# A change to a kernel

A Trainium2 kernel in raw Bass. Each change is traced through the code before it is run; then its result is given, and at the end why.

## The inputs

From the reference program:

~~~python
D_MODEL = 2048
BATCH = 1
SEQ = 256
DEPTH = 2
CHUNK = 64
EPS = 1e-6
M_HEADS = 8
M_DV = D_MODEL // 2 // M_HEADS
M_DK = M_DV // 2
M_CONV = 4
G_HEADS = 4
G_DV = D_MODEL // 2 // G_HEADS
G_DK = G_DV // 2
G_RANK = 16
G_TAU = 16.0
S5_GROUP = 16
S5_GROUPS = D_MODEL // S5_GROUP
S5_STATE = 64
D_FF = ((8 * D_MODEL) // 3 + 127) // 128 * 128
FFN_CONV = 3
M_QK = M_HEADS * M_DK
M_V = M_HEADS * M_DV
G_QK = G_HEADS * G_DK
G_V = G_HEADS * G_DV
SPLITS = (M_QK, M_QK, M_V, M_V, M_HEADS, M_HEADS, G_QK, G_QK, G_V, G_V, G_RANK)
SPLIT_IDX = tuple(np.cumsum(SPLITS)[:-1].tolist())
IN_WIDTH = sum(SPLITS)
MIX_WIDTH = M_V + G_V
N_EVEN = (DEPTH + 1) // 2
N_ODD = DEPTH // 2
kernel_name = "hybrid_mlstm_gla_s5_streaming_encoder"
~~~

The reference program's inputs, by name, type and shape:

~~~text
x: float32 [1, 256, 2048]
norm_mix: float32 [2, 2048]
norm_ffn: float32 [2, 2048]
ffn_w_up: float32 [2, 2048, 11008]
ffn_conv_w: float32 [2, 3, 11008]
ffn_conv_b: float32 [2, 11008]
ffn_w_down: float32 [2, 5504, 2048]
norm_final: float32 [2048]
w_in: float32 [1, 2048, 6176]
m_conv_w: float32 [1, 4, 1024]
m_conv_b: float32 [1, 1024]
m_b_igate: float32 [1, 8]
m_b_fgate: float32 [1, 8]
m_head_norm: float32 [1, 1024]
g_w_gate: float32 [1, 16, 512]
g_b_gate: float32 [1, 512]
g_head_norm: float32 [1, 1024]
w_out: float32 [1, 2048, 2048]
s5_lambda_re: float32 [1, 128, 64]
s5_lambda_im: float32 [1, 128, 64]
s5_log_dt: float32 [1, 128]
s5_b_re: float32 [1, 128, 64, 16]
s5_b_im: float32 [1, 128, 64, 16]
s5_c_re: float32 [1, 128, 16, 64]
s5_c_im: float32 [1, 128, 16, 64]
s5_d: float32 [1, 2048]
s5_w_glu: float32 [1, 2048, 2048]
s5_b_glu: float32 [1, 2048]
~~~

## The kernel

This version passes the check below. Parts that the changes do not touch are left out, as marked.

~~~python
import math
from contextlib import ExitStack, contextmanager
import concourse.bass as bass
from concourse import mybir
P = 128
D = 2048
L = 256
KT = D // P
FF = ((8 * D) // 3 + P - 1) // P * P
FT = FF // P
EPS = 1e-6
M_HEADS, M_DV, M_DK = 8, 128, 64
G_HEADS, G_DV, G_DK, G_RANK, G_TAU = 4, 256, 128, 16, 16.0
HEADS = M_HEADS + G_HEADS
G_ROW = 32
ROWS = G_ROW + HEADS
S5_P, S5_N = 16, 64
S5_G = D // S5_P
PAIRS = S5_G // 2
T5 = 4
C5 = L // T5
MID = C5 // 2
SLOTS = 4
Y_PARTS = [(0, 4), (4, 8), (8, 12), (12, 14), (14, 16)]
BT = 8
# ... lines 26 to 31 stand in the diff
IN_TILES = 49
B_IN, B_OUT = 0, 2 * IN_TILES
B_UP0 = B_OUT + 2 * KT
B_DN0 = B_UP0 + 4 * FT
B_GLU = B_DN0 + 6 * KT
B_UP1 = B_GLU + 2 * KT
B_DN1 = B_UP1 + 4 * FT
B_END = B_DN1 + 6 * KT
V_GROUPS, V_BLOCKS = 4, 8
Q_OUT = IN_TILES - KT
Q_UP0 = Q_OUT + KT
Q_DN0 = Q_UP0 + 2 * FT
Q_GLU = Q_DN0 + KT
Q_UP1 = Q_GLU + KT
Q_DN1 = Q_UP1 + 2 * FT
N_UP0 = Q_OUT - 1
N_GLU = N_UP0 + 2 * FT
N_UP1 = N_GLU + KT
COLS = {}
_at = 0
for _name, _n in (("g_mix0", KT), ("g_ffn0", KT), ("g_mix1", KT), ("g_ffn1", KT), ("g_final", KT),
                  ("up0", FT * 8), ("up1", FT * 8), ("mconv", 8 * 5), ("b_i", 1), ("b_f", 1),
                  ("b_g", G_HEADS), ("g_mhead", M_HEADS), ("g_ghead", 2 * G_HEADS), ("s5_d", KT),
                  ("b_glu", KT), ("gqk_scale", 2 * G_HEADS),
                  ("inv_dv", 1), ("eps_row", 1), ("one", 1), ("eps", 1)):
    COLS[_name] = _at
    _at += _n
NCOLS = _at
class Chain:
    def __init__(self, eng, sem):
# ... lines 62 to 67 left out
    def loop(self, start, end, per):
        n0 = self.n
        with self.eng.Fori(start, end) as i:
            self.off = per * (i - start)
            yield i
            assert self.n - n0 == per, f"{self.n - n0} steps in the body"
        self.n, self.off = n0 + per * (end - start), 0
def hybrid_encoder(nc, t, out):
    f32, f32r, i32, u32 = mybir.dt.float32, mybir.dt.float32r, mybir.dt.int32, mybir.dt.uint32
    ACT, ALU = mybir.ActivationFunctionType, mybir.AluOpType
    V, A, G, TE = nc.vector, nc.scalar, nc.gpsimd, nc.tensor
    MUL, ADD, SUB, MAX, MIN = ALU.mult, ALU.add, ALU.subtract, ALU.max, ALU.min
    ctx = ExitStack()
    with ctx:
# ... lines 82 to 88 left out
        s5_rot = nc.dram_tensor("s5_rot", [KT, P, 2, 4 * C5], f32, kind="Internal").ap()
        u_dram = nc.dram_tensor("u_dram", [KT // 2, P, T5 * 2 * C5], f32, kind="Internal").ap()
# ... lines 91 to 95 left out
        with ExitStack() as phase:
# ... lines 97 to 104 left out
            us = ph("us", [P, T5, KT, C5])
# ... lines 106 to 143 left out
        with ExitStack() as phase:
            aa = ph("aa", [P, FT, 2, L], f32r)
            ah, al = aa[:, :, 0, :], aa[:, :, 1, :]
        with ExitStack() as phase:
            pad = ph("pad", [P, ROT_FREE, 2, L])
            rot_c = ph("rot_c", [P, PAIRS, C5])
            rot_s = ph("rot_s", [P, PAIRS, C5])
            rot_t = ph("rot_t", [P, 2, PAIRS * C5 // 2])
        with ExitStack() as phase:
            uu = ph("uu", [P, 4, 4, 4, C5])
            p_op = ph("p_op", [P, SLOTS, 4 * 2, S5_N])
            rot = ph("rot", [P, SLOTS, 2, 4, C5])
            t_op = ph("t_op", [P, SLOTS, 4, T5 * S5_P])
            c_op = ph("c_op", [P, SLOTS, 2 * 4, T5 * S5_P])
            qq = ph("qq", [P, 2, 2, 4, C5])
            yg = ph("yg", [P, 4, 4, 4, C5])
        x_up = (xx, aa[:, XA:XA + KT, :, :])
# ... lines 161 to 190 left out
        rr5 = rstd[:, 0:C5]
# ... lines 192 to 224 left out
        rot_new, rot_whole, rot_out = sem("rot_new"), sem("rot_whole"), sem("rot_out")
# ... lines 226 to 247 left out
        def act_split(a, b0, n, i, js):
            for j in js:
                s, first, per = place(b0, n, j)
                a.wait_ge(raw_full[s], 16 * first + 16 * per * i)
                if b0 + j >= RING or not isinstance(i, int):
                    a.wait_ge(block_used, b0 + j - RING + 1 + n * i)
                A.activation(hi[:, s, :], raw[:, s, :], ACT.Copy).then_inc(hi_done, 1)
        def dve_split(v, b0, n, i, js):
            for j in js:
                s, _, _ = place(b0, n, j)
                v.wait_ge(hi_done, b0 + j + 1 + n * i)
                V.tensor_tensor(lo[:, s, :], raw[:, s, :], hi[:, s, :].bitcast(f32),
                                SUB).then_inc(lo_done, 1)
        def pe_tile(p, b0, n, i, j0, q, q_i, blocks, x2, ready, step=None):
            bank = acc[q % 2]
            if q >= 2 or not isinstance(q_i, int):
# ... lines 264 to 282 left out
        def low_half(a, q, used, **kw):
            a.wait_ge(block_used, used)
            A.activation(lowt[:, q % 2, :], acc[q % 2][:, L:], ACT.Copy, **kw).then_inc(low_done, 1)
# ... lines 286 to 288 left out
        def pool_squares(g, chain, n, q0, new=tile_read):
# ... lines 290 to 309 left out
        def act_norm(a, n):
            a.wait_ge(norm_sum, n)
            A.activation(root_t[:, :], pb[5][:, 0:L // P], ACT.Sqrt, bias=col("eps"),
                         scale=1.0 / D).then_inc(norm_root, 1)
# ... lines 314 to 331 left out
        def gain_high(a, layer, k, done, value):
            a.wait_ge(done, value)
            A.activation(xh_of(layer)[:, bass.ds(k, 1), :], h[:, bass.ds(k, 1), :], ACT.Copy,
                         scale=par[:, bass.ds(COLS[f"g_ffn{layer}"] + k, 1)]).then_inc(xh_new, 1)
        def gain_low(v, layer, k):
            v.wait_ge(xh_new, KT // 2 + layer * KT + k + 1)
            V.scalar_tensor_tensor(xl_of(layer)[:, bass.ds(k, 1), :], h[:, bass.ds(k, 1), :],
                                   par[:, bass.ds(COLS[f"g_ffn{layer}"] + k, 1)],
                                   xh_of(layer)[:, bass.ds(k, 1), :].bitcast(f32), MUL, SUB).then_inc(xl_new, 1)
        def ut_pair(g):
            return ut[:, g // 2 % 2, g % 2 * 2:g % 2 * 2 + 2, :]
        def dve_scaled(v, n, gain, between=None):
            for g in range(KT // 2):
                if g >= 4:
                    v.wait_ge(xl_new, 8 * (n - 1) + g - 3)
                for k in range(2):
                    last = V.scalar_tensor_tensor(ut_pair(g)[:, k, :], h[:, 2 * g + k, :], col(gain, 2 * g + k),
# ... lines 349 to 359 left out
        def act_high(a, n):
            for g in range(KT // 2):
                a.wait_ge(u_new, 8 * (n - 1) + g + 1)
                A.activation(xh[:, 2 * g:2 * g + 2, :], ut_pair(g), ACT.Copy).then_inc(xh_new, 1)
        block = ctx.enter_context(nc.Block())
        @block.sync
        def _(sp):
# ... lines 367 to 371 left out
            def fetch(b0, n, i, j, src, width):
                s, _, _ = place(b0, n, j)
                if b0 + j >= RING or not isinstance(i, int):
                    sp.wait_ge(lo_done, b0 + j - RING + 1 + n * i)
                sp.dma_start(raw[:, s, 0:width], src).then_inc(raw_full[s], 16)
            def fetch_columns(name, b0, blocks, base=0):
# ... lines 378 to 380 left out
                with sp.Fori(1, blocks // 4) as i:
                    for j in range(4):
                        fetch(b0, 4, i, j, w[base + 4 * i + j, :, :], BW)
            def fetch_down(name, b0, before=None, start=0):
                w = t[name]
                def pair(i):
                    for m in range(2):
                        first = isinstance(i, int) and i == 0 and m == 0
                        if before is not None and not first:
                            before(i, m)
                        k = 0
                        for j, nk in enumerate(DOWN_BLOCKS):
                            fetch(b0, 12, i, 6 * m + j, w[2 * i + m, :, k * P:(k + nk) * P], nk * P)
                            k += nk
                            if before is not None and first and j == RING - 1:
# ... lines 396 to 398 left out
                with sp.Fori(start, KT // 2) as i:
                    pair(i)
            def load_bc(i, s):
                kt = 2 * i + s
                if isinstance(i, int):
# ... lines 404 to 407 left out
                for part, name in enumerate(("s5_b", "s5_c")):
                    sp.dma_start(bc_in[:, s, part, :, :, :].rearrange("p m a n -> p (m a n)"),
                                 t[name][:, bass.ds(kt * 4 * 2 * S5_P, 4 * 2 * S5_P)]).then_inc(bc_full[s], 16)
# ... lines 411 to 415 left out
            fetch_down("down0", B_DN0, before=load_bc, start=1)
# ... lines 417 to 429 left out
            def load_rot(kt):
# ... lines 431 to 433 left out
                sp.dma_start(rot[:, s, :, :, :].rearrange("p a m c -> p a (m c)"),
                             s5_rot[kt, :, :, :]).then_inc(rot_full[s], 16)
# ... lines 436 to 473 left out
            with sp.Fori(1, KT // 2) as i:
# ... lines 475 to 483 left out
        def _(g):
# ... lines 485 to 518 left out
            for part in TWO_PI:
                chain(G.tensor_scalar(z(12), z(1), -part, None, MUL))
# ... lines 521 to 593 left out
            def turns(n, m0, m1):
# ... lines 595 to 597 left out
                gr, gi = (rho[:, 0, part, pr].unsqueeze(2).broadcast_to([P, m1 - m0, n]) for part in range(2))
                c, s = rot_c[:, pr, MID:MID + n], rot_s[:, pr, MID:MID + n]
# ... lines 600 to 603 left out
                G.tensor_tensor(rot_c[:, pr, MID + n:MID + 2 * n], w[:, 0], w[:, 1], SUB)
                return G.tensor_tensor(rot_s[:, pr, MID + n:MID + 2 * n], w[:, 2], w[:, 3], ADD)
# ... lines 606 to 613 left out
            G.memset(rot_c[:, :, MID], 1.0)
            G.memset(rot_s[:, :, MID], 0.0)
            for part, x in enumerate((rot_c, rot_s)):
                G.tensor_scalar(x[:, :, MID + 1], rho[:, 1, part, :], 1.0, None, MUL)
                ins = G.tensor_scalar(rho[:, 0, part, :], rho[:, 1, part, :], 1.0, None, MUL)
# ... lines 619 to 622 left out
            for i in range(KT - 1):
# ... lines 624 to 637 left out
                if i == 3:
                    next_unit()
                    G.tensor_scalar(rot_c[:, :, 0], rho[:, 0, 0, :], 1.0, None, MUL)
                    G.tensor_scalar(rot_s[:, :, 0], rho[:, 0, 1, :], -1.0, None, MUL).then_inc(rot_new, 1)
            g.wait_ge(block_used, B_DN0)
# ... lines 643 to 649 left out
            def input_powers(kt):
# ... lines 651 to 657 left out
                fr, fi = (coef[:, part, pairs].unsqueeze(2).broadcast_to([P, 4, S5_P]) for part in range(2))
# ... lines 659 to 664 left out
                for part in range(2):
                    for d in range(2):
                        ins = G.tensor_tensor(
                            pq_pt[:, d], bbar[:, s, :, d, :].unsqueeze(3).broadcast_to([P, 4, S5_P, T5]),
                            pow_in[:, pairs, :, (part + d) % 2].unsqueeze(2).broadcast_to([P, 4, S5_P, T5]), MUL)
                    chain(ins)
                    o = pt[:, s, :, part, :].rearrange("p m (c r) -> p m c r", c=S5_P)
                    ins = G.tensor_tensor(o, pq_pt[:, 0], pq_pt[:, 1], ADD if part else SUB)
                    if part == 0:
# ... lines 674 to 695 left out
            for kt in range(KT):
# ... lines 697 to 700 left out
                for a in range(2):
                    ins = G.tensor_tensor(xo[o][:, 2 * a:2 * a + 2, :, 1:], qq[:, o, :, :, 0:C5 - 1],
                                          rot[:, s, a, :, 0:C5 - 1].unsqueeze(1).broadcast_to([P, 2, 4, C5 - 1]), MUL)
# ... lines 704 to 708 left out
        def _(a):
            chain = Chain(a, act_chain)
            for q in range(4):
                a.wait_ge(x_in[q], 16)
                A.activation(x_sq[:, q, :, :], h[:, 4 * q:4 * q + 4, :], ACT.Square).then_inc(sq_new, 1)
            act_split(a, B_IN, 4, 0, range(LEAD))
# ... lines 715 to 717 left out
            act_split(a, B_IN, 4, 0, range(LEAD, 2 * LEAD))
            act_split(a, B_IN + 4, 4, 0, range(2))
            low_half(a, 1, B_IN + 4, scale=col("gqk_scale", 0))
            act_split(a, B_IN + 4, 4, 0, range(2, 4))
            a.wait_ge(neg2_new, 1)
            A.activation(xk[:, 0, :, :], xk[:, 0, :, :], ACT.Exp)
            chain(A.activation(rows[:, 2, :], rows[:, 2, :], ACT.Exp))
            A.activation(xk[:, 0, :, :], xk[:, 0, :, :], ACT.Ln, bias=col("one"))
            A.activation(rows[:, 2, :], rows[:, 2, :], ACT.Ln, bias=col("one", n=M_HEADS)).then_inc(ln_done, 1)
            low_half(a, 2, B_IN + 6, scale=col("gqk_scale", 1))
            with a.Fori(1, 4) as i:
                for m in range(2):
                    act_split(a, B_IN + 4, 4, i, range(2 * m, 2 * m + 2))
                    low_half(a, 1 + m, B_IN + 4 + 2 * m + 4 * i,
                             scale=par[:, bass.ds(COLS["gqk_scale"] + 2 * i + m, 1)])
            def tanh_of_conv(i, m):
                a.wait_ge(conv_new, 1 + m + 2 * i)
                A.activation(th[:, m, :], cg[:, :], ACT.Tanh, scale=0.5).then_inc(tanh_done, 1)
            def conv_tile(i, m):
                act_split(a, B_IN + 20, 4, i, range(2 * m, 2 * m + 2))
                if m == 1:
                    tanh_of_conv(i, 0)
                elif not isinstance(i, int):
# ... lines 741 to 744 left out
            with a.Fori(1, 4) as i:
# ... lines 746 to 749 left out
            A.activation(exp_m, rows[:, 4, :], ACT.Exp, scale=-2.0).then_inc(em_new, 1)
            for i in range(8):
                act_split(a, B_IN + 36, 4, i, range(2))
                a.wait_ge(gla_x, i + 1)
                A.activation(xk[:, i % 2, :, :], xk[:, i % 2, :, :], ACT.Exp,
                             scale=1.0 / G_TAU).then_inc(gla_e, 1)
                act_split(a, B_IN + 36, 4, i, range(2, 4))
                if i % 2 == 1:
                    g = i // 2
                    a.wait_ge(block_used, B_IN + 34 + V_BLOCKS * (g + 1))
                    A.activation(vals[:, 1, 4 * P * g:4 * P * (g + 1)], (pb[5] if g % 2 == 0 else acc[1])[:, :],
                                 ACT.Copy).then_inc(v_copied, 1)
            def numerators(m):
                a.wait_ge(num_done, m + 1)
                if m < M_HEADS:
                    if m >= 1:
                        a.wait_ge(rows_done, m)
                    A.activation(nt[:, m, :], pb[4][:, 0:L], ACT.Copy)
                    A.activation(sq[:, 0:L], pb[4][:, 0:L], ACT.Square).then_inc(num_read, 1)
                else:
# ... lines 770 to 772 left out
                    A.activation(nt[:, x:x + 2, :], bank[:, :].rearrange("p (a b) -> p a b", a=2), ACT.Copy)
                    A.activation(tab[:, m % 2, :], bank[:, :], ACT.Square).then_inc(num_read, 1)
            for k in range(16):
                b = B_IN + 68 + 2 * k
                act_split(a, b, 4, 0, range(2))
                if 0 <= k - 5 < M_HEADS:
                    numerators(k - 5)
                if k == 13:
                    a.wait_ge(rows_done, M_HEADS)
                    A.activation(dd, pb[5][0:M_HEADS, 0:L], ACT.Square).then_inc(dd_square, 1)
                    numerators(M_HEADS)
                    numerators(M_HEADS + 1)
                if k >= 14:
                    numerators(M_HEADS + k - 12)
                if k == 15:
                    a.wait_ge(dd_new, 1)
                    A.activation(rss, rss, ACT.Sqrt, bias=col("eps_row", n=ROWS),
                                 scale=col("inv_dv", n=ROWS)).then_inc(root_rows, 1)
                m = k - 3
                if 0 <= m < M_HEADS:
                    a.wait_ge(xe_new, m + 1)
                    A.activation(xe[:, m % 2, :, :], xe[:, m % 2, :, :], ACT.Exp).then_inc(e_new, 1)
                low_half(a, 17 + k, b)
                if k >= 2:
                    a.wait_ge(gate_new, k - 1)
                a.wait_ge(tile_read, 18 + k)
                A.activation(th[:, k % 2, :], sumt[:, (17 + k) % 2, :], ACT.Tanh,
                             scale=0.5).then_inc(tanh_done, 1)
            def mix_high(q):
                a.wait_ge(mix_new, 2 * q + 2)
                A.activation(ah[:, 4 * q:4 * q + 4, :], nt[:, 4 * q:4 * q + 4, :], ACT.Copy).then_inc(mixh_new, 1)
            a.wait_ge(block_used, B_OUT)
            mix_high(0)
            mix_high(1)
            act_split(a, B_OUT + LEAD, 4, 0, range(1))
            mix_high(2)
            mix_high(3)
            act_split(a, B_OUT + LEAD, 4, 0, range(1, 4))
            gain_high(a, 0, 0, tile_read, Q_OUT + 1)
            def out_pair(i):
                act_split(a, B_OUT + LEAD, 4, i, range(2))
# ... lines 814 to 826 stand in the diff
                act_split(a, b_up + LEAD, 4, 0, range(1, 2))
                act_norm(a, n)
                act_split(a, b_up + LEAD, 4, 0, range(2, 3))
                def first_tap(i, m, o):
                    a.wait_ge(scaled_new, 2 * layer * FT + 1 + m + 2 * i)
                    if not isinstance(i, int) or i > 0:
                        a.wait_ge(a_new, layer * FT + i)
                    base = COLS[f"up{layer}"] + 8 * i + 4 * m
                    A.activation(o[:, :], sumt[:, (q_up + m) % 2, :], ACT.Identity,
                                 scale=par[:, bass.ds(base + 2, 1)],
                                 bias=par[:, bass.ds(base + 3, 1)]).then_inc(tap_new, 1)
                def high(i, to, at):
                    a.wait_ge(a_new, layer * FT + i + 1)
                    A.activation(to[:, bass.ds(i - at, 1), 0, :], th[:, 1:2, :], ACT.Copy).then_inc(ah_new, 1)
                def up_pair(i, to, at, last=False):
# ... lines 842 to 849 stand in the diff
                    if not last:
                        act_split(a, b_up + LEAD + 3, 4, i, range(2, 3))
                    first_tap(i, 1, cv)
                    if not last:
                        act_split(a, b_up + LEAD + 3, 4, i, range(3, 4))
# ... lines 855 to 869 stand in the diff
                else:
                    with a.Fori(1, XA) as i:
                        up_pair(i, aa, 0)
                    with a.Fori(XA, XA + KT) as i:
                        up_pair(i, xx, XA)
                    with a.Fori(XA + KT, FT - 1) as i:
                        up_pair(i, aa, 0)
                up_pair(FT - 1, aa, 0, last=True)
# ... lines 878 to 886 stand in the diff
                    A.activation(sqt_root[:, 0:C5], pb[5][:, 0:C5], ACT.Sqrt, bias=col("eps"),
                                 scale=1.0 / D).then_inc(norm_root, 1)
                    store_c(KT // 2 - 1, 1)
# ... lines 890 to 897 stand in the diff
                a.dma_start(s5_c[kt, :, :], cp[:, s, :, :, :].rearrange("p a m n -> p (a m n)")
                            ).then_inc(s5_dma_c[s], 16)
            def gained(i, s):
                kt = 2 * i + s
                a.wait_ge(tile_read, Q_DN0 + 1 + kt)
                A.activation(us[:, :, bass.ds(kt, 1), :].squeeze(2),
                             h[:, bass.ds(kt, 1), :].squeeze(1).rearrange("p (c j) -> p j c", j=T5), ACT.Copy,
                             scale=par[:, bass.ds(COLS["g_mix1"] + kt, 1)]).then_inc(us_new, 1)
            def store_u(i):
                a.wait_ge(us_new, 2 * i + 2)
                if not (isinstance(i, int) and i == 0):
                    a.wait_ge(u_out, 16 * i)
                a.dma_start(u_dram[i, :, :].rearrange("p (j n) -> p j n", j=T5),
                            us[:, :, bass.ds(2 * i, 2), :].rearrange("p j k c -> p j (k c)")).then_inc(u_out, 16)
# ... lines 912 to 918 stand in the diff
                    ins = A.activation(bd[r, s, :, :, S5_P * two:S5_P * (two + 1)], bbar[r, s, :, :, :], ACT.Copy)
                ins.then_inc(s5_bd_new, 1)
            def store_p_t(i, s):
                kt = 2 * i + s
                a.wait_ge(s5_kt_turned, kt + 1)
                if not (isinstance(i, int) and kt == 0):
                    a.wait_ge(s5_dma_p, 32 * kt)
                    a.wait_ge(s5_dma_t, 16 * kt)
                A.activation(pt_t.rearrange("p (w m n) -> p m w n", w=2, m=4),
                             pb[0][:, :].rearrange("p (m w n) -> p m w n", m=4, w=2), ACT.Copy)
                k = pb[2][:, 0:S5_P * T5].rearrange("p (c r) -> p c r", r=T5)
                for j in range(T5):
                    ins = A.activation(k_win[:, j, :, j:T5], k[:, :, 0:T5 - j], ACT.Copy)
                ins.then_inc(s5_p_out, 1)
                a.wait_ge(s5_p_out, kt + 1)
                half = 4 * S5_N
                for part in range(2):
                    a.dma_start(s5_p[kt, :, half * part:half * (part + 1)].rearrange("(w x) n -> x w n", w=2),
                                pt_t[S5_N * part:S5_N * (part + 1), :].rearrange("x (w n) -> x w n", w=2)
# ... lines 938 to 955 stand in the diff
            def steps_of(kt):
                if kt >= 2:
                    a.wait_ge(q_new, kt - 1)
                A.activation(rdat[:, kt % 2, :, 1:], r_step[:, 4 * kt:4 * kt + 4].unsqueeze(2).broadcast_to(
                    [P, 4, C5 - 1]), ACT.Copy).then_inc(r_new, 1)
            def gelu(x):
                a.wait_ge(y_done, 2 * x + 2)
                A.activation(yg[:, x // 2, :, x % 2 * 2:x % 2 * 2 + 2, :],
                             pb[x % 2][:, :].rearrange("p (m k c) -> p m k c", m=4, k=2),
                             ACT.Gelu_apprx_tanh).then_inc(yg_pair, 1)
            def move_y(x):
                k0, k1 = Y_PARTS[x]
                a.wait_ge(yg_pair, k1 // 2)
                for m in range(4):
                    a.dma_start(ych[2 * S5_P * m:2 * S5_P * (m + 1), k0 // 4, :, k0 % 4:k0 % 4 + k1 - k0, :]
                                .rearrange("p j k c -> p j (k c)"),
                                yg[:, k0 // 4, m, k0 % 4:k0 % 4 + k1 - k0, :].rearrange("p k c -> p (k c)")
                                ).then_inc(ys_in[x], 16)
            def gelu_high(x):
                k0, k1 = Y_PARTS[x]
                a.wait_ge(ys_in[x], 64)
                A.activation(tiles(xh, k0, k1), ych[:, k0 // 4, :, k0 % 4:k0 % 4 + k1 - k0, :], ACT.Copy).then_inc(glh_new, 1)
            def gate(i, m):
                low_half(a, Q_GLU + m, B_GLU + 2 * m + 2 + 8 * i)
                a.wait_ge(tile_read, Q_GLU + 1 + m + 4 * i)
                A.activation(th[:, m % 2, :], sumt[:, (Q_GLU + m) % 2, :], ACT.Tanh, scale=0.5,
                             bias=hb_glu[:, bass.ds(4 * i + m, 1)]).then_inc(tanh_done, 1)
            a.wait_ge(x_zero, 1)
            steps_of(0)
            steps_of(1)
            for kt in range(KT + 2):
# ... lines 987 to 999 left out
                if kt == 15:
                    gelu_high(2)
                    act_split(a, B_GLU + LEAD, 8, 0, range(0, 2))
# ... lines 1003 to 1005 left out
            def glu_tile(i, m):
                act_split(a, B_GLU + LEAD, 8, i, range(2 * m, 2 * m + 1))
                gain_high(a, 1, 4 * i + m - 1, glu_new, 4 * i + m)
                act_split(a, B_GLU + LEAD, 8, i, range(2 * m + 1, 2 * m + 2))
# ... lines 1010 to 1012 left out
            with a.Fori(1, KT // 4) as i:
# ... lines 1014 to 1018 left out
        def _(v):
# ... lines 1020 to 1025 left out
            for part in LN2:
                chain(V.scalar_tensor_tensor(z(0), z(1), -part, z(0), MUL, ADD))
# ... lines 1028 to 1038 left out
            dve_split(v, B_IN, 4, 0, range(1))
# ... lines 1040 to 1049 left out
            dve_scaled(v, 1, "g_mix0", lambda: dve_split(v, B_IN, 4, 0, range(1, LEAD)))
            dve_split(v, B_IN, 4, 0, range(LEAD, 2 * LEAD))
# ... lines 1052 to 1055 left out
            dve_split(v, B_IN + 4, 4, 0, range(2))
            def gqk_tile(i, m):
                v.wait_ge(low_done, 1 + m + 2 * i)
                V.scalar_tensor_tensor(gqk[:, bass.ds(2 * i + m, 1), :].squeeze(1), acc[(1 + m) % 2][:, 0:L],
                                       par[:, bass.ds(COLS["gqk_scale"] + 2 * i + m, 1)],
# ... lines 1061 to 1069 left out
            dve_split(v, B_IN + 4, 4, 0, range(2, 4))
            gqk_tile(0, 1)
            with v.Fori(1, 4) as i:
                for m in range(2):
                    dve_split(v, B_IN + 4, 4, i, range(2 * m, 2 * m + 2))
                    gqk_tile(i, m)
            def conv(q, low, used, o, base, taps):
# ... lines 1077 to 1079 left out
                chain(V.tensor_scalar(o[:, :], x, par[:, bass.ds(base + taps - 1, 1)],
                                      par[:, bass.ds(base + taps, 1)], MUL, ADD))
                for d in range(1, taps):
                    ins = V.scalar_tensor_tensor(o[:, d:L], x[:, 0:L - d],
                                                 par[:, bass.ds(base + taps - 1 - d, 1)], o[:, d:L],
# ... lines 1085 to 1088 left out
            def silu(i, m):
                v.wait_ge(tanh_done, 1 + m + 2 * i)
                chain(V.scalar_tensor_tensor(mqk[:, bass.ds(2 * i + m, 1), :], th[:, m:m + 1, :], 1.0,
                                             cgv[:, 0:1, :], ADD, MUL))
            def conv_tile(i, m, split=True):
                if split:
                    dve_split(v, B_IN + 20, 4, i, range(2 * m, 2 * m + 2))
                if m == 1:
                    silu(i, 0)
                elif not isinstance(i, int):
                    silu(i - 1, 1)
                conv(9 + m, 9 + m + 2 * i, 10 + m + 2 * i, cg, COLS["mconv"] + 5 * (2 * i + m), 4)
            dve_split(v, B_IN + 20, 4, 0, range(2))
# ... lines 1102 to 1108 left out
            dve_split(v, B_IN + 20, 4, 0, range(2, 3))
            conv_tile(0, 0, False)
            dve_split(v, B_IN + 20, 4, 0, range(3, 4))
# ... lines 1112 to 1117 left out
            with chain.loop(1, 4, 2 * 4) as i:
# ... lines 1119 to 1151 left out
            for i in range(8):
                dve_split(v, B_IN + 36, 4, i, range(2))
# ... lines 1154 to 1158 left out
                dve_split(v, B_IN + 36, 4, i, range(2, 4))
# ... lines 1160 to 1198 left out
            for k in range(16):
                dve_split(v, B_IN + 68 + 2 * k, 4, 0, range(2))
# ... lines 1201 to 1241 left out
            dve_split(v, B_OUT + LEAD, 4, 0, range(1))
# ... lines 1243 to 1246 left out
            dve_split(v, B_OUT + LEAD, 4, 0, range(1, 2))
# ... lines 1248 to 1253 left out
            dve_split(v, B_OUT + LEAD, 4, 0, range(2, 4))
            gain_low(v, 0, 0)
            residual_tile(0, 1, Q_OUT, B_OUT + 4)
            with chain.loop(1, KT // 2, 2) as i:
                for m in range(2):
                    dve_split(v, B_OUT + LEAD, 4, i, range(2 * m, 2 * m + 2))
                    gain_low(v, 0, 2 * i + m - 1)
                    residual_tile(i, m, Q_OUT, B_OUT + 2 * m + 2 + 4 * i)
            def ffn(b_up, b_dn, q_up, q_dn, n, layer):
                dve_last_square(v, *((tile_read, Q_OUT + KT) if layer == 0 else (glu_new, KT)))
                dve_split(v, b_up + LEAD, 4, 0, range(0, 1))
                gain_low(v, layer, KT - 1)
                dve_split(v, b_up + LEAD, 4, 0, range(1, 2))
                dve_diag(v, chain, n)
                dve_split(v, b_up + LEAD, 4, 0, range(2, 3))
                n_up = (N_UP0, N_UP1)[layer]
                def whole(i, m):
                    joined(v, q_up + m, n_up + 1 + m + 2 * i).then_inc(tile_read, 1)
                def scale(i, m):
                    v.wait_ge(tile_read, q_up + 1 + m + 2 * i)
                    x = sumt[:, (q_up + m) % 2, :]
                    V.tensor_tensor(x, x, pb[5][:, L:], MUL).then_inc(scaled_new, 1)
                def taps(i, m, o):
                    v.wait_ge(tap_new, 2 * layer * FT + 1 + m + 2 * i)
                    x, base = sumt[:, (q_up + m) % 2, :], COLS[f"up{layer}"] + 8 * i + 4 * m
                    for d in (1, 2):
                        ins = V.scalar_tensor_tensor(o[:, d:L], x[:, 0:L - d], par[:, bass.ds(base + 2 - d, 1)],
                                                     o[:, d:L], MUL, ADD)
                        if d == 1:
                            chain(ins)
                    ins.then_inc(conv_new, 1)
                def product(i):
                    v.wait_ge(conv_new, 8 + 2 * layer * FT + 2 + 2 * i)
                    v.wait_ge(tanh_done, 24 + layer * (FT + KT) + 1 + i)
                    V.tensor_tensor(th[:, 1, :], th[:, 0, :], cv[:, :], MUL).then_inc(a_new, 1)
                def low(i, to, at):
                    v.wait_ge(ah_new, layer * FT + 1 + i)
                    V.tensor_tensor(to[:, bass.ds(i - at, 1), 1, :], th[:, 1:2, :],
                                    to[:, bass.ds(i - at, 1), 0, :].bitcast(f32), SUB).then_inc(al_new, 1)
                def up_pair(i, to, at, last=False):
                    whole(i, 0)
                    if isinstance(i, int) and i == 0:
                        dve_split(v, b_up + LEAD + 3, 4, i, range(0, 1))
                        dve_spread(v, n)
                        scale(i, 0)
                    else:
# ... lines 1300 to 1307 stand in the diff
                        dve_split(v, b_up + LEAD + 3, 4, i, range(2, 3))
                    taps(i, 1, cv)
                    product(i)
                    if not last:
                        dve_split(v, b_up + LEAD + 3, 4, i, range(3, 4))
                    low(i, to, at)
                up_pair(0, aa, 0)
                if layer == 0:
                    with chain.loop(1, FT - 1, 2) as i:
                        up_pair(i, aa, 0)
                else:
                    with chain.loop(1, XA, 2) as i:
                        up_pair(i, aa, 0)
                    with chain.loop(XA, XA + KT, 2) as i:
                        up_pair(i, xx, XA)
                    with chain.loop(XA + KT, FT - 1, 2) as i:
                        up_pair(i, aa, 0)
                up_pair(FT - 1, aa, 0, last=True)
# ... lines 1326 to 1342 stand in the diff
                for d, (x, y) in enumerate(((cr, 2 * part), (ci, 1 - part))):
                    last = V.tensor_tensor(
                        pq_cp[:, d], x.unsqueeze(3).broadcast_to([P, 4, S5_P, T5]),
                        powers[:, bass.ds(4 * kt, 4), 0:T5, y].unsqueeze(2).broadcast_to([P, 4, S5_P, T5]), MUL)
                last.then_inc(s5_cq_new, 1)
            def output_sum(i, s, part):
                o = cp[:, s, part, :, :].rearrange("p m (c r) -> p m c r", c=S5_P)
# ... lines 1350 to 1372 stand in the diff
            V.tensor_scalar(hb_glu[:, :], par[:, COLS["b_glu"]:COLS["b_glu"] + KT], 0.5, None, MUL)
            V.memset(lowt[:, :, :].rearrange("p s (m c) -> p (s m) c", c=C5)[:, :, 0], 0.0).then_inc(x_zero, 1)
            v.wait_ge(norm_root, 3)
            chain(V.reciprocal(rr5, sqt_root[:, 0:C5]))
            def scaled(q, k0, k1):
                for x in range(2 * q + k0 // 2, 2 * q + k1 // 2):
                    v.wait_ge(u_in[x], 16)
                x = uu[:, q, :, k0:k1, :]
                V.tensor_tensor(x, x, rr5.unsqueeze(1).unsqueeze(1).broadcast_to([P, 4, k1 - k0, C5]),
                                MUL).then_inc(uk_new, 1)
            def rotate_in(kt):
                s, o = kt % SLOTS, kt % 2
                v.wait_ge(x_done, kt + 1)
                v.wait_ge(rot_full[s], 16 * (kt // SLOTS) + 16)
                if kt >= 2:
                    v.wait_ge(q_new, kt - 1)
                x = states[(kt + 1) % 3][:, :].rearrange("p (a m c) -> p a m c", a=2, m=4)
                for a, to in enumerate((by_cos[o], by_sin[o])):
                    ins = V.tensor_tensor(to, x, rot[:, s, a, :, :].unsqueeze(1).broadcast_to([P, 2, 4, C5]), MUL)
                ins.then_inc(x_read, 1)
            def turned(kt):
                o = kt % 2
                v.wait_ge(x_read, kt + 1)
                V.tensor_tensor(by_sin[o][:, 1], by_cos[o][:, 0], by_sin[o][:, 1], ADD)
                V.tensor_tensor(by_sin[o][:, 0], by_cos[o][:, 1], by_sin[o][:, 0], SUB).then_inc(in_new, 1)
            def scan(kt):
                o = kt % 2
                v.wait_ge(in_new, kt + 1)
                v.wait_ge(r_new, kt + 1)
                if kt >= 2:
                    v.wait_ge(xo_new, kt - 1)
                for part in range(2):
                    ins = V.tensor_tensor_scan(qq[:, o, part, :, :].rearrange("p m c -> p (m c)"),
                                               rdat[:, o, :, :].rearrange("p m c -> p (m c)"),
                                               by_sin[o][:, 1 - part].rearrange("p m c -> p (m c)"), 0.0, MUL, ADD)
# ... lines 1408 to 1413 left out
            def gated(i, m):
                joined(v, Q_GLU + m, N_GLU + 1 + m + 4 * i).then_inc(tile_read, 1)
                v.wait_ge(tanh_done, 24 + FT + 1 + m + 4 * i)
                chain(V.scalar_tensor_tensor(cg[:, :].rearrange("p (j c) -> p j c", j=T5),
                                             th[:, m % 2, :].rearrange("p (j c) -> p j c", j=T5), 1.0,
                                             ych[:, bass.ds(i, 1), :, m, :].squeeze(1), ADD, MUL))
                hv = h[:, bass.ds(4 * i + m, 1), :].squeeze(1).rearrange("p (c j) -> p j c", j=T5)
# ... lines 1421 to 1437 left out
            dve_split(v, B_GLU + LEAD, 8, 0, range(0, 2))
# ... lines 1439 to 1441 left out
            def glu_tile(i, m):
                dve_split(v, B_GLU + LEAD, 8, i, range(2 * m, 2 * m + 1))
                gain_low(v, 1, 4 * i + m - 1)
                dve_split(v, B_GLU + LEAD, 8, i, range(2 * m + 1, 2 * m + 2))
# ... lines 1446 to 1448 left out
            with chain.loop(1, KT // 4, 4) as i:
# ... lines 1450 to 1459 left out
        def _(p):
# ... lines 1461 to 1469 left out
            xx_at, aa_at = (lambda k: xx[:, k, :, :]), (lambda k: aa[:, k, :, :])
            up_at = (xx_at, lambda k: x_up[1][:, k, :, :])
            down_at = (aa_at, lambda k: xx[:, k - XA, :, :] if XA <= k < XA + KT else aa[:, k, :, :])
# ... lines 1473 to 1482 left out
            def pairs_of_tiles(b0, q0, n, x2, ready, start=0):
                with p.Fori(start, n) as i:
# ... lines 1485 to 1495 left out
            def value_blocks(g, js):
                banks = pb[4:6] if g % 2 == 0 else acc
                if js[0] == 0:
# ... lines 1499 to 1503 left out
                for j in js:
# ... lines 1505 to 1631 left out
            def out_part(m, j):
# ... lines 1633 to 1637 left out
                for x in range(BT):
# ... lines 1639 to 1641 left out
                    if k == 0:
                        TE.matmul(bank[:, :], hi[:, s, w], aa[:, k, :, :], start=True, stop=False)
                        last = TE.matmul(bank[:, L:], lo[:, s, w], aa[:, k, 0, :], start=False, stop=False)
                    else:
                        TE.matmul(bank[:, L:], lo[:, s, w], aa[:, k, 0, :], start=False, stop=False)
                        last = TE.matmul(bank[:, :], hi[:, s, w], aa[:, k, :, :], start=False, stop=k == KT - 1)
# ... lines 1648 to 1653 left out
            def ffn(b_up, b_dn, q_up, q_dn, n, layer):
# ... lines 1655 to 1662 left out
                pe_tile(p, b_up, 4, 0, 0, q_up, 0, two, up_at[layer], always, first_rows)
                pe_tile(p, b_up, 4, 0, 2, q_up + 1, 0, two, up_at[layer], always, second_rows)
                pairs_of_tiles(b_up, q_up, FT, up_at[layer], always, start=1)
                def down(i, m):
                    pe_tile(p, b_dn, 12, i, 6 * m, q_dn + m, 2 * i, DOWN_BLOCKS, down_at[layer],
                            lambda k: p.wait_ge(al_new, layer * FT + k))
                if layer == 1:
                    with p.Fori(0, KT // 2) as i:
                        down(i, 0)
                        down(i, 1)
                    return
                for s in range(2):
                    down(0, s)
                    kt_turn(0, s, s == 1)
                with p.Fori(1, KT // 2) as i:
                    for s in range(2):
                        down(i, s)
                        kt_turn(i, s, True)
            halves = [slice(S5_N * two, S5_N * (two + 1)) for two in range(2)]
            def kt_turn(i, s, wait):
# ... lines 1683 to 1688 left out
                for m in range(4):
                    for part in range(2):
                        TE.matmul(pb[2][32 * m:32 * m + 32, 0:T5 * S5_P], bd[:, s, m, part, :],
                                  cp[:, s, part, m, :], start=part == 0, stop=False, skip_group_check=True)
                TE.matmul(pb[2][:, 0:S5_P * T5].rearrange("p (c r) -> p c r", r=T5)[:, :, 0], ident[:, :],
                          skip[:, bass.ds(kt, 1), :].squeeze(1), start=False, stop=True, skip_group_check=True)
# ... lines 1695 to 1698 left out
            ffn(B_UP0, B_DN0, Q_UP0, Q_DN0, 2, 0)
            p.wait_ge(ssq_ready, 2)
            for j in range(T5):
                last = TE.matmul(pb[5][:, 0:C5], steps[:, j, :, :, :].rearrange("p w q r -> p (w q r)"),
                                 ssq[:, :].rearrange("p (c j) -> p j c", j=T5)[:, j], start=j == 0, stop=j == T5 - 1)
            last.then_inc(norm_sum, 1)
            def chunk_states(kt):
# ... lines 1706 to 1710 left out
                for part in range(2):
                    for m in range(4):
                        for r in halves:
                            last = TE.matmul(states[(kt + 1) % 3][r, part * L + m * C5:part * L + (m + 1) * C5],
                                             p_op[r, s, 4 * part + m, :], uu[r, kt // 4, m, kt % 4, :],
                                             start=True, stop=True)
                last.then_inc(x_done, 1)
            def chunk_outputs(kt):
# ... lines 1719 to 1722 left out
                cols = [slice(m * 2 * C5 + o * C5, m * 2 * C5 + (o + 1) * C5) for m in range(4)]
# ... lines 1724 to 1729 left out
                for m in range(4):
                    for x, part in ((0, 0), (1, 1), (2, 1)):
                        for r in halves:
                            last = TE.matmul(bank[r, cols[m]], c_op[r, s, 4 * part + m, :], xo[o][r, x, m, :],
# ... lines 1734 to 1782 left out
def lay_out(inp):
# ... lines 1784 to 1799 left out
    for n in range(2):
        up = f["ffn_w_up"][n].reshape(D, 2, FT, P).transpose(0, 2, 1, 3).reshape(D, 2 * FT * P)
        arrays[f"up{n}"] = _blocks(up, 2 * FT)
        down = f["ffn_w_down"][n].reshape(FT, P, KT, P).transpose(2, 1, 0, 3)
        arrays[f"down{n}"] = np.ascontiguousarray(down).reshape(KT, P, FT * P)
# ... lines 1805 to 1852 left out
~~~

## The check

Each version is built for the chip and then run in the instruction-level simulator with its race detector on. The run must end, and the outputs must be finite and agree with the reference within bounds. A version can fail by a data race, a semaphore race, a deadlock, NaN or inf, wrong values, a read of memory that it has not written, or a refusal by the build. The simulator fills memory that was never written with NaN and refuses most reads of bytes that still belong to an earlier tile.

## Change 1, to the kernel above

~~~diff
--- before.py
+++ after.py
@@ -26,6 +26,7 @@
 BW = BT * P
 RING = 4
 LEAD = 2
+LEAD_DN = 3
 DOWN_BLOCKS = [8, 7, 7, 7, 7, 7]
 ROT_FREE = 19
 XA = 8
@@ -814,13 +815,8 @@
                 gain_high(a, 0, 2 * i - 1, tile_read, Q_OUT + 2 * i)
                 act_split(a, B_OUT + LEAD, 4, i, range(2, 4))
                 gain_high(a, 0, 2 * i, tile_read, Q_OUT + 1 + 2 * i)
-            with a.Fori(1, KT // 2 - 2) as i:
+            with a.Fori(1, KT // 2) as i:
                 out_pair(i)
-            a.wait_ge(rot_new, 1)
-            A.activation(rot_c[:, :, 1:MID], rot_c[:, :, C5 - 1:MID:-1], ACT.Copy)
-            out_pair(KT // 2 - 2)
-            A.activation(rot_s[:, :, 1:MID], rot_s[:, :, C5 - 1:MID:-1], ACT.Copy, scale=-1.0).then_inc(rot_whole, 1)
-            out_pair(KT // 2 - 1)
             def ffn(b_up, b_dn, q_up, n, layer):
                 act_split(a, b_up + LEAD, 4, 0, range(0, 1))
                 gain_high(a, layer, KT - 1, *((tile_read, Q_OUT + KT) if layer == 0 else (glu_new, KT)))
@@ -842,8 +838,7 @@
                     low_half(a, q_up, b_up + 2 + 4 * i)
                     act_split(a, b_up + LEAD + 3, 4, i, range(0, 1))
                     first_tap(i, 0, cg)
-                    if not last:
-                        act_split(a, b_up + LEAD + 3, 4, i, range(1, 2))
+                    act_split(a, b_up + LEAD + 3, 4, i, range(1, 2))
                     a.wait_ge(conv_new, 8 + 2 * layer * FT + 1 + 2 * i)
                     A.activation(th[:, 0, :], cg[:, :], ACT.Silu).then_inc(tanh_done, 1)
                     low_half(a, q_up + 1, b_up + 4 + 4 * i)
@@ -855,15 +850,19 @@
                     high(i, to, at)
                 up_pair(0, aa, 0)
                 if layer == 0:
+                    a.wait_ge(rot_new, 1)
+                    A.activation(rot_c[:, :, 1:MID], rot_c[:, :, C5 - 1:MID:-1], ACT.Copy)
+                    up_pair(1, aa, 0)
+                    A.activation(rot_s[:, :, 1:MID], rot_s[:, :, C5 - 1:MID:-1], ACT.Copy,
+                                 scale=-1.0).then_inc(rot_whole, 1)
                     a.wait_ge(rot_whole, 1)
-                    with a.Fori(1, KT + 1) as i:
+                    with a.Fori(2, KT + 2) as i:
                         up_pair(i, aa, 0)
                         for part, x in enumerate((rot_c, rot_s)):
-                            a.dma_start(s5_rot[bass.ds(i - 1, 1), :, part, :].squeeze(0),
-                                        x[:, bass.ds(4 * i - 4, 4), :].rearrange("p m c -> p (m c)")
+                            a.dma_start(s5_rot[bass.ds(i - 2, 1), :, part, :].squeeze(0),
+                                        x[:, bass.ds(4 * i - 8, 4), :].rearrange("p m c -> p (m c)")
                                         ).then_inc(rot_out, 16)
-                    with a.Fori(KT + 1, ROT_FREE) as i:
-                        up_pair(i, aa, 0)
+                    up_pair(KT + 2, aa, 0)
                     a.wait_ge(rot_out, 32 * KT)
                     with a.Fori(ROT_FREE, FT - 1) as i:
                         up_pair(i, aa, 0)
@@ -878,9 +877,11 @@
                 if layer == 0:
                     down_and_store(0, 0)
                     down_and_store(0, 1)
-                    with a.Fori(1, KT // 2) as i:
+                    with a.Fori(1, KT // 2 - 1) as i:
                         down_and_store(i, 0)
                         down_and_store(i, 1)
+                    down_and_store(KT // 2 - 1, 0)
+                    down_and_store(KT // 2 - 1, 1)
                     gained(KT // 2 - 1, 1)
                     store_u(KT // 2 - 1)
                     a.wait_ge(norm_sum, 3)
@@ -890,8 +891,8 @@
                     store_p_t(KT // 2 - 1, 1)
                 else:
                     with a.Fori(0, KT // 2 - 1) as i:
-                        act_split(a, b_dn + LEAD, 12, i, range(12))
-                    act_split(a, b_dn + LEAD, 12, KT // 2 - 1, range(12 - LEAD))
+                        act_split(a, b_dn + LEAD_DN, 12, i, range(12))
+                    act_split(a, b_dn + LEAD_DN, 12, KT // 2 - 1, range(12 - LEAD_DN))
             def store_c(i, s):
                 kt = 2 * i + s
                 a.wait_ge(s5_kt_new, kt + 1)
@@ -912,7 +913,7 @@
             def diagonal(i, s):
                 kt = 2 * i + s
                 a.wait_ge(s5_b_new, kt + 1)
-                if not isinstance(i, int):
+                if not (isinstance(i, int) and i == 0):
                     a.wait_ge(s5_kt_turned, kt - 1)
                 for two in range(2):
                     r = slice(S5_N * two, S5_N * (two + 1))
@@ -938,18 +939,19 @@
                                 ).then_inc(s5_dma_p, 16)
                 a.dma_start(s5_t[kt, :, :], k_win[:, :, :, :].rearrange("p j c r -> p (j c r)")).then_inc(s5_dma_t, 16)
             def down_and_store(i, m):
-                act_split(a, B_DN0 + LEAD, 12, i, range(6 * m, 6 * m + 2))
-                first = isinstance(i, int)
+                act_split(a, B_DN0 + LEAD_DN, 12, i, range(6 * m, 6 * m + 2))
+                first = isinstance(i, int) and i == 0
                 last_kt = (i, 0) if m else (i - 1, 1)
                 if not (first and m == 0):
                     gained(*last_kt)
                 diagonal(i, m)
-                act_split(a, B_DN0 + LEAD, 12, i, range(6 * m + 2, 6 * m + 4))
+                act_split(a, B_DN0 + LEAD_DN, 12, i, range(6 * m + 2, 6 * m + 4))
                 if not (first and m == 0):
                     store_c(*last_kt)
                 if not first and m == 0:
                     store_u(i - 1)
-                act_split(a, B_DN0 + LEAD, 12, i, range(6 * m + 4, 6 * m + 6))
+                glu_next = isinstance(i, int) and 2 * i + m == KT - 1
+                act_split(a, B_DN0 + LEAD_DN, 12, i, range(6 * m + 4, 6 * m + (5 if glu_next else 6)))
                 if not (first and m == 0):
                     store_p_t(*last_kt)
             ffn(B_UP0, B_DN0, Q_UP0, 2, 0)
@@ -1300,8 +1302,7 @@
                         scale(i, 0)
                         dve_split(v, b_up + LEAD + 3, 4, i, range(0, 1))
                     taps(i, 0, cg)
-                    if not last:
-                        dve_split(v, b_up + LEAD + 3, 4, i, range(1, 2))
+                    dve_split(v, b_up + LEAD + 3, 4, i, range(1, 2))
                     whole(i, 1)
                     scale(i, 1)
                     if not last:
@@ -1326,17 +1327,19 @@
                 if layer == 0:
                     down_and_form(0, 0)
                     down_and_form(0, 1)
-                    with chain.loop(1, KT // 2, 2) as i:
+                    with chain.loop(1, KT // 2 - 1, 2) as i:
                         down_and_form(i, 0)
                         down_and_form(i, 1)
+                    down_and_form(KT // 2 - 1, 0)
+                    down_and_form(KT // 2 - 1, 1)
                 else:
                     def down(i, js):
                         for m in range(2):
-                            dve_split(v, b_dn + LEAD, 12, i, js[m])
+                            dve_split(v, b_dn + LEAD_DN, 12, i, js[m])
                             residual_tile(i, m, q_dn, b_dn + 6 * m + 6 + 12 * i)
                     with chain.loop(0, KT // 2 - 1, 2) as i:
                         down(i, (range(6), range(6, 12)))
-                    down(KT // 2 - 1, (range(6), range(6, 12 - LEAD)))
+                    down(KT // 2 - 1, (range(6), range(6, 12 - LEAD_DN)))
             def output_products(i, s, part):
                 kt = 2 * i + s
                 cr, ci = bc_in[:, s, 1, :, 0, :], bc_in[:, s, 1, :, 1, :]
@@ -1350,23 +1353,24 @@
                 return V.tensor_tensor(o, pq_cp[:, 0], pq_cp[:, 1], SUB)
             def down_and_form(i, s):
                 kt = 2 * i + s
-                first = isinstance(i, int)
-                dve_split(v, B_DN0 + LEAD, 12, i, range(6 * s, 6 * s + 1))
+                first = isinstance(i, int) and i == 0
+                dve_split(v, B_DN0 + LEAD_DN, 12, i, range(6 * s, 6 * s + 1))
                 v.wait_ge(bc_full[s], 32 * i + 32)
                 if not first:
                     v.wait_ge(s5_kt_turned, kt - 1)
                     v.wait_ge(s5_dma_c[s], 16 * i)
                 output_products(i, s, 0)
-                dve_split(v, B_DN0 + LEAD, 12, i, range(6 * s + 1, 6 * s + 2))
+                dve_split(v, B_DN0 + LEAD_DN, 12, i, range(6 * s + 1, 6 * s + 2))
                 v.wait_ge(s5_cq_new, 3 * kt + 1)
                 output_sum(i, s, 0).then_inc(s5_cq_new, 1)
-                dve_split(v, B_DN0 + LEAD, 12, i, range(6 * s + 2, 6 * s + 3))
+                dve_split(v, B_DN0 + LEAD_DN, 12, i, range(6 * s + 2, 6 * s + 3))
                 v.wait_ge(s5_cq_new, 3 * kt + 2)
                 output_products(i, s, 1)
-                dve_split(v, B_DN0 + LEAD, 12, i, range(6 * s + 3, 6 * s + 4))
+                dve_split(v, B_DN0 + LEAD_DN, 12, i, range(6 * s + 3, 6 * s + 4))
                 v.wait_ge(s5_cq_new, 3 * kt + 3)
                 output_sum(i, s, 1).then_inc(s5_kt_new, 1)
-                dve_split(v, B_DN0 + LEAD, 12, i, range(6 * s + 4, 6 * s + 6))
+                glu_next = isinstance(i, int) and 2 * i + s == KT - 1
+                dve_split(v, B_DN0 + LEAD_DN, 12, i, range(6 * s + 4, 6 * s + (5 if glu_next else 6)))
                 residual_tile(i, s, Q_DN0, B_DN0 + 6 * s + 6 + 12 * i)
             ffn(B_UP0, B_DN0, Q_UP0, Q_DN0, 2, 0)
             v.wait_ge(block_used, B_GLU)
~~~

### Trace

1. Hunks in order.
 - `LEAD_DN = 3` is added.
 - ACT: the two mirror copies of `rot_c`/`rot_s` leave the out projection, and `Fori(1, KT // 2)` covers all its `out_pair` calls.
 - ACT `up_pair`: split j=1 now also runs when `last`.
 - ACT, layer 0: the mirrors sit around `up_pair(1)`; the `s5_rot` stores run over i=2..17; `up_pair(18)` is peeled (`rot_new`, `rot_whole`, `rot_out`).
 - ACT down, layer 0: loop 1..6, then i=7 peeled; layer 1: `LEAD_DN`.
 - `diagonal`: the test for the first trip.
 - `down_and_store`: `LEAD_DN`, `first`, `glu_next`.
 - DVE: the same for `up_pair`, both down loops and `down_and_form`.

2. Constants. FT=43, B_OUT=98, B_UP0=130, B_DN0=302, B_GLU=398, B_UP1=430, B_DN1=602, B_END=698.

3. Does every block get split exactly once? Out pairs end at B_OUT+2+31 = B_UP0+1. The ffn head takes b_up+2..4. `up_pair(i)` takes b_up+5+4i+{0..3}; i=41 ends at b_up+172. The last pair, i=42, takes j=0 (b_up+173 = b_dn+1) and now j=1 (b_dn+2). Down starts at b_dn+3. In layer 0, trip i=7, m=1 ends at j=10: 302+3+84+10 = 399 = B_GLU+1. The next call is `B_GLU + LEAD` = 400. For m=0, 2i+m=14, so `glu_next` is false and all six are split. Layer 1 ends at j=8: 602+3+84+8 = 697 = B_END-1. DVE uses the same ranges. The stream is gapless, so the cumulative `hi_done` and `lo_done` values hold. The inside of `place` is left out; it receives the absolute block with the same strides 4 and 12.

4. Can the extra split of b_dn+2 in the last up pair block? ACT waits `block_used` >= b_dn-1, so block b_up+170, the first of tile m=1, must be used. That tile needs its bank, released by `whole(41, 1)`, and the split of block 170, done in pair 41. Neither depends on what ACT does after this split. DVE splits after `taps(i, 0, cg)`, whose `tap_new` ACT raised before its split. The order agrees. SP's `fetch` of b_dn+2 needs `lo_done` b_dn-1, already met, and precedes the `j == RING - 1` branch. Closed.

5. Does the deeper lead close a cycle in down, layer 0? Count blocks relative to tile kt. ACT now splits 3,4, then `gained(kt-1)`, `diagonal(kt)`, 5,6, `store_c(kt-1)`, 7,8, `store_p_t(kt-1)`. Block 4 needs block 0 of tile kt used, and PE runs `kt_turn(kt-1)` before that tile. This is a new dependency: formerly the first two splits stopped at block 3.
 What the printed code shows of `kt_turn(kt-1)`: it reads `bd` from `diagonal(kt-1)` and `cp` from DVE's trip kt-1, and overwrites `pb[2]`, which `store_p_t(kt-2)` reads. `diagonal(kt-1)` and `store_p_t(kt-2)` both lie in ACT's trip kt-1, before the split in question. DVE's `cp(kt-1)` comes after its splits through block 6 of that trip, and ACT has finished those too. `s5_dma_c[s] >= 16 * i` in DVE's trip kt-1 needs `store_c(kt-3)`, issued in ACT's trip kt-2. No edge leads back to ACT's trip kt.

6. Does block 8 outrun PE? Its hi slot needs block 4 of the same tile used; PE needs lo of block 4, split at the trip's second position. `residual_tile` waits for six blocks, the last with lo 5, split before it. Closed, for layer 1 also.

7. Does the SP side close? Block 6 (block 0 of tile kt+1) is now split by DVE before `output_sum(i, s, 1).then_inc(s5_kt_new, 1)`, where formerly it came after. SP issues `load_bc(kt+1)` before fetching that block. Slot s of `bc_in` was last read for tile kt-1, whose products are finished by then. The exact wait in `load_bc` stands in left-out lines. A wait for kt's own `s5_kt_new` would now deadlock, but with two slots only kt-1 has to be done. This remains a residual doubt, not a finding.

8. First trips. In tile 0, block 3 is fetched before the late load in the first pair, and block 4 needs block 0 used, which depends on `al_new`. `diagonal(0, 0)` and DVE's `bc_full[0] >= 32` follow. Nothing that PE's tile 0 needs comes from them beyond the splits of blocks 3 to 5. DVE splits block 3, waits `bc_full`, then splits 4: the load depends on no DVE step after block 3 in the printed lines.

9. Peeled i=7. Every `isinstance(i, int)` that tests for the first down trip must now mean i==0. `first` and `diagonal` were changed to say so. `store_u(6)` waits `u_out` 96; `store_p_t` tests `kt == 0`; `gained`, `store_c` and `store_p_t` already received integer 7. DVE's `v.wait_ge(s5_kt_turned, kt - 1)` is 13 and 14; `s5_dma_c[s]` 112 = seven earlier stores. `residual_tile` with integer 7 already occurs in layer 1. `chain.loop(1, 7, 2)` leaves n advanced by 12 and off 0, so the two peeled steps continue correctly.

10. Rotation memory. `pad` is 19·2·256·4 = 38912 bytes, `aa`'s first 19 tiles. `rot_c` and `rot_s` start there. The moved mirrors run after `up_pair(0)`, and tiles 0..18 stay within the pad. ACT's tile 19 starts only after `a.wait_ge(rot_out, 32 * KT)`; 16 trips × 2 stores × 16 = 512 = 32·16. DVE's low half of tile 19 waits `ah_new`, hence behind it. `up_pair` covers 0, 1, 2..17, 18, 19..41, 42: all once.

11. Are the stored columns right? i=2 stores tile 0 from columns 0..3; i=17 stores tile 15 from 60..63, of PAIRS=64. The mirror source 63..33 is 31 elements, into 1..31. ACT waits `rot_new` for the pool's half, and `rot_whole` before the DMAs; ScalarE is strict FIFO per the Trainium skill's TensorE page, so the `rot_c` copy precedes the `rot_s` one. No operand shape is new.

12. Does moving `rot_whole` later stall anyone? ACT needs pool squares for `act_norm(a, 2)` before `up_pair(0)`. A pool wait on `rot_whole` before those would hang, but the pool writes `rot_*` only before `rot_new`, in the lines printed; it has no need of the mirror. Integer i=1 in ACT's `first_tap` satisfies `i > 0`, so it waits `a_new` >= 1. Closed.

13. Weighing. Counts, ring order and peeled trips all agree. The riskiest new access is the early split of block 4 across `kt_turn(kt-1)`, closed by `store_p_t(*last_kt)` and `diagonal(i, m)` lying in ACT's previous trip. The remaining doubt is the unseen wait in `load_bc`. The forecast is a pass, with a deadlock as the likeliest alternative.

Verdict before the run: it passes the check (chance of passing: 86 in 100).

### Result

The version passed the check. It also gave the right result on a Trainium2 chip.

## Why change 1 passed

A near version deadlocked:

~~~text
DeadlockException: Deadlock detected!
simulate(): machine quiescent with 53 timeline(s) still parked — deadlock:
  core 0 I-1752: parked on SemWait { wait: SyncWait { sync_type: semaphore, id: 116, ant_name: Some("tile_read"), wait_mode: sem_ge_imm, wait_value: Some(151), wait_reg: None }, receive_overhead_ns: 35 }
  core 0 I-3274: parked on SemWait { wait: SyncWait { sync_type: semaphore, id: 115, ant_name: Some("block_used"), wait_mode: sem_ge_imm, wait_value: Some(393), wait_reg: None }, receive_overhead_ns: 8 }
[cut]
~~~

From that version to this one:

~~~diff
--- before.py
+++ after.py
@@ -941,5 +941,5 @@
             def down_and_store(i, m):
                 act_split(a, B_DN0 + LEAD_DN, 12, i, range(6 * m, 6 * m + 2))
-                first = isinstance(i, int)
+                first = isinstance(i, int) and i == 0
                 last_kt = (i, 0) if m else (i - 1, 1)
                 if not (first and m == 0):
~~~

ACT's final down trip is now peeled: `down_and_store(KT // 2 - 1, 0)` gets a Python integer 7, so `isinstance(i, int)` no longer means the first trip. The line that keeps it right is `first = isinstance(i, int) and i == 0`. Before the change, tile 14 ran inside the `Fori`, where i is a loop value.

In the near version `first` is true at i=7, m=0. `gained(6, 1)`, `store_c(6, 1)`, `store_u(6)` and `store_p_t(6, 1)` vanish, and tile 13 is never stored. DVE's trip for tile 15 waits for `s5_dma_c[1]` to reach 16·7 = 112, while six stores give 96. Its `residual_tile` is then never reached, and `tile_read` cannot reach 135+16 = 151, the value in the message.

The other wait, `block_used` 393, is what ACT's split of block 396 needs (396−4+1), its second in the last trip. Block 392 follows `kt_turn` of tile 14 on the tensor engine. That turn likely waits for `store_p_t` of tile 13, which reads `pb[0]` and `pb[2]`, but the wait is in left-out lines. The message names neither engine.

The deciding rule comes from the code: a trip test by type fails once another trip is peeled.

The trace in hindsight. The forecast was right. Step 9 decided it: every integer test for the first down trip must now mean i==0, and `first` and `diagonal` say so. Recounted, its 112, 13 and 14, and the chain advance of 12 hold.



Step 5's new dependency, block 4 behind `kt_turn` of the tile before, fits the near run's `block_used` 393. It rested on the printed part of `kt_turn` only. Step 7 left the wait in `load_bc` open, and step 12 assumed unseen pool code. The passing run rules out a deadlock from either in the simulator. The chip run also ended with the right result.

To carry over. When the last trip of a loop is peeled into a call with a Python integer, check every `isinstance(i, int)` in the called helpers, and count what a wrongly skipped block would have incremented against the later cumulative waits.
